# A change to a kernel

A Trainium2 kernel in raw Bass. Each change is traced through the code before it is run; then its result is given, and at the end why.

## The inputs

From the reference program:

~~~python
D_MODEL = 1024
BATCH = 1
SEQ = 512
DEPTH = 2
GRID_W = 64
CTX_LEN = 256
EPS = 1e-6
LRU_WIDTH = D_MODEL // 2
LRU_BLOCKS = 8
LRU_BLOCK_W = LRU_WIDTH // LRU_BLOCKS
LRU_C = 8.0
CONV_W = 4
CONV_LEFT = 2
ATT_HEADS = 4
ATT_DH = 64
ATT_DV = 2 * ATT_DH
ATT_QK_W = ATT_HEADS * 2 * ATT_DH
ATT_WIDTH = ATT_HEADS * ATT_DV
Q_BLOCK = 128
ROPE_BASE = 10000.0
EVEN_IN = 2 * LRU_WIDTH + 2 * ATT_QK_W + ATT_WIDTH
EVEN_MIX = LRU_WIDTH + ATT_WIDTH
S5_GROUP = 16
S5_GROUPS = D_MODEL // S5_GROUP
S5_STATE = 64
S5_CHUNK = 128
N_EXPERTS = 64
TOP_K = 6
D_EXPERT = 256
ROUTED_SCALE = 2.5
MOE_BLOCK = 128
kernel_name = 'hybrid_rglru_diffattn_s5_moe_prefix_dit'
~~~

The reference program's inputs, by name, type and shape:

~~~text
x: float32 [1, 512, 1024]
c: float32 [1, 1024]
ctx: float32 [1, 256, 1024]
c_ctx: float32 [1024]
mod_w: float32 [2, 1024, 6144]
mod_b: float32 [2, 6144]
norm1_g: float32 [2, 1024]
norm2_g: float32 [2, 1024]
ar_w_in: float32 [1, 1024, 2560]
ar_w_out: float32 [1, 1024, 1024]
lru_conv_w: float32 [1, 4, 512]
lru_conv_b: float32 [1, 512]
lru_lam: float32 [1, 2, 512]
lru_r_w: float32 [1, 2, 8, 64, 64]
lru_r_b: float32 [1, 2, 512]
lru_i_w: float32 [1, 2, 8, 64, 64]
lru_i_b: float32 [1, 2, 512]
attn_q_g: float32 [1, 64]
attn_k_g: float32 [1, 64]
attn_lam_q1: float32 [1, 64]
attn_lam_k1: float32 [1, 64]
attn_lam_q2: float32 [1, 64]
attn_lam_k2: float32 [1, 64]
attn_subln_g: float32 [1, 128]
s5_a_re: float32 [1, 2, 64, 64]
s5_a_im: float32 [1, 2, 64, 64]
s5_log_step: float32 [1, 2, 64, 64]
s5_b_re: float32 [1, 2, 64, 64, 16]
s5_b_im: float32 [1, 2, 64, 64, 16]
s5_c_re: float32 [1, 2, 64, 16, 64]
s5_c_im: float32 [1, 2, 64, 16, 64]
s5_d: float32 [1, 1024]
s5_glu_w: float32 [1, 1024, 2048]
s5_glu_b: float32 [1, 2048]
router_w: float32 [2, 1024, 64]
router_bias: float32 [2, 64]
exp_w_gate: float32 [2, 64, 1024, 256]
exp_w_up: float32 [2, 64, 1024, 256]
exp_w_down: float32 [2, 64, 256, 1024]
sh_w_gate: float32 [2, 1024, 256]
sh_w_up: float32 [2, 1024, 256]
sh_w_down: float32 [2, 256, 1024]
~~~

## The kernel

This version passes the check below. Parts that the changes do not touch are left out, as marked.

~~~python
import math
from contextlib import ExitStack
import numpy as np
import concourse.bass as bass
from concourse import mybir
F32, BF16, I32, U32 = mybir.dt.float32, mybir.dt.bfloat16, mybir.dt.int32, mybir.dt.uint32
ALU = mybir.AluOpType
ACT = mybir.ActivationFunctionType
AX = mybir.AxisListType
P = 128
D = 1024
KD = D // P
# ... lines 13 to 23 left out
        self.eng, self.sem, self.n = eng, sem, 0
# ... lines 25 to 38 left out
LAT, CTX = 512, 256
NTOK = LAT + CTX
NL, NT0 = LAT // P, NTOK // P
LRU, LF = 512, 4
DH, DV, NH = 64, 128, 4
XLAT, XCTX = 0, LAT + 3
XPAD = LAT + CTX + 6
def mixer0(nc, io, st):
    x, QK, ident, modc = st['x'], st['rows'], st['ident'], st['modc']
    ctx = ExitStack()
    with nc.cleanup_on_exit(), ctx:
        def sb(name, shape, dt=F32):
            return ctx.enter_context(nc.sbuf_tensor(f"{name}_a", shape, dt))
        def sem(name):
            return nc.alloc_semaphore(f"{name}_a")
        hT = sb("hT", [P, KD, NTOK])
        qT, kT = hT[:, 0:NH, :], hT[:, NH:2 * NH, :]
        W = sb("W", [P, 2, KD, 512])
        w_out = W[:].rearrange("p a k (two n) -> p (a k two n)", two=1).rearrange("p (k n) -> p k n", n=D)
        o = QK[:, 0:3, :].rearrange("p t d -> p (t d)").rearrange("p (t h d) -> p t h d", h=NH, d=DV)
        ybT = QK[:, 3:6, :].rearrange("p t d -> p (t d)").rearrange("p (h n) -> p h n", n=NTOK)
        V = sb("V", [P, NT0, NH * DV])
# ... lines 61 to 65 left out
        R, I, A, T = (RIAT[:, j] for j in range(4))
# ... lines 67 to 88 left out
        ps = ctx.enter_context(nc.psum_tensor("ps_a", [P, 8 * 512], F32))
# ... lines 90 to 93 left out
        w_in = [sem(f"w_in{b}") for b in range(2)]
# ... lines 95 to 99 left out
        S = {n: sem(n) for n in names.split()}
# ... lines 101 to 103 left out
        UNITS = [(t, h) for t in range(NT0) for h in range(NH)]
# ... lines 105 to 153 left out
        def _(act):
# ... lines 155 to 177 left out
            def lru(r):
                d, fp = ROUNDS[r]
                for j in range(2):
                    for ri, dst in enumerate((R, I)):
# ... lines 182 to 186 left out
                        act.activation(dst[:, j, :], bank(lru_bank(n), NTOK), ACT.Sigmoid,
                                       bias=pcol[:, f, 7 + 2 * ri + d:8 + 2 * ri + d]).then_inc(S['sig_done'], 1)
# ... lines 189 to 199 left out
            def token_tiles(c):
                for t in range(NT0):
                    n = c * NT0 + t
                    act.wait_ge(S['tm_mm'], n + 1)
                    dst = QK[:, t, c * 512:(c + 1) * 512] if c < 2 else V[:, t, :]
# ... lines 205 to 224 left out
            def exps(u):
                t, _ = UNITS[u]
                k0 = key0(t)
# ... lines 228 to 252 left out
        def _(dve):
# ... lines 254 to 273 left out
            for f in range(LF):
                dve.wait_ge(S['xa_done'], 2 * f + 2)
                src, dst = xa[:, f % 2, :], xc[:, f, 0:XPAD - 3]
# ... lines 277 to 284 left out
            def lru(r):
# ... lines 286 to 299 left out
                dst = hs[:, fs, :] if d == 0 else T
# ... lines 301 to 316 left out
            def norm_rope(c):
                for t in range(NT0):
                    dve.wait_ge(S['tm_done'], c * NT0 + t + 1)
                    src = QK[:, t, c * 512:(c + 1) * 512]
# ... lines 321 to 328 left out
            def finish_rope(c):
                dve.wait_ge(S['qsd_done'], c + 1)
                for t in range(NT0):
                    src = QK[:, t, c * 512:(c + 1) * 512].rearrange("p (h e) -> p h e", e=DH)
# ... lines 333 to 335 left out
                for t in range(NT0):
                    src = QK[:, t, c * 512:(c + 1) * 512].rearrange("p (h e) -> p h e", e=DH)
# ... lines 338 to 382 left out
            def maxes(u):
                k0 = key0(UNITS[u][0])
# ... lines 385 to 398 left out
            for u, (t, h) in enumerate(UNITS):
                k0, b = key0(t), u % 2
# ... lines 401 to 435 left out
        def _(pe):
# ... lines 437 to 564 left out
            def project(t, branch):
                for n in range(2):
                    for k in range(LF * branch, LF * branch + LF):
                        rows = gate[:, k, t * P:(t + 1) * P] if k < LF else ybT[:, k - LF, t * P:(t + 1) * P]
# ... lines 569 to 600 left out
def moe_blocks(nc, io, st, layer, n_tok, ctx_tiles):
# ... lines 602 to 615 left out
    with nc.cleanup_on_exit(), ctx:
        def sb(name, shape, dt=F32):
            return ctx.enter_context(nc.sbuf_tensor(f"{name}_l{layer}", shape, dt))
        def sem(name):
            return nc.alloc_semaphore(f"{name}_l{layer}")
# ... lines 621 to 624 left out
        ident = sb("ident", [P, P])
# ... lines 626 to 672 left out
        ss = sb("ss", [P, NT])
# ... lines 674 to 677 left out
        acc, acc1 = (slots[0][k][:, 0:NT * D].rearrange("p (t d) -> p t d", t=NT) for k in range(2))
# ... lines 679 to 697 left out
        S = [{n: sem(f"{n}_{s}") for n in
              ("onehot_done gate_sum id_sum idx_mm idx_done pool_go xT_mm xT_done gu_mm silu_done hid_done hidT_mm hidT_done y_mm y_done").split()}
             for s in "wn"]
# ... lines 701 to 707 left out
        W, N = S
# ... lines 709 to 711 left out
        def count(eng, kind):
            at = 4 * kind + 2
            return eng.value_load(table[0:1, at:at + 1], min_val=0, max_val=(most_wide, NE)[kind])
# ... lines 715 to 726 left out
        def _(sp):
# ... lines 728 to 755 left out
            def load_down(kind, slot, i):
                e = expert(sp, kind, i)
                rows = ("e (p k) n -> p (e k) n", "e (k p) n -> p (e k) n")[kind]
# ... lines 759 to 895 left out
        def _(act):
# ... lines 897 to 924 left out
            rows = {'w0': [0, 0], 'w1': [0, 1], 'n': [0, None]}
# ... lines 926 to 1155 left out
        def _(pe):
# ... lines 1157 to 1209 left out
            def pick(kind, i):
# ... lines 1211 to 1216 left out
            def rows_wide(b, half):
                rows = xg_w[b % 3][:].rearrange("p (a c k) -> p a k c", a=2, k=KD // 2)
# ... lines 1219 to 1221 left out
            def rows_narrow(b):
                rows = xg_n[b % 3][:].rearrange("p (c k) -> p k c", k=KD // 2)
# ... lines 1224 to 1330 left out
SG, SI, SP_, SL = 64, 16, 64, 8
NQ = SL + 1
GB = 8
TWO_PI = 2.0 * math.pi
PI_PARTS = (6.28125, float(np.float32(TWO_PI - 6.28125)),
# ... lines 1336 to 1354 stand in the diff
    ctx = ExitStack()
    with nc.cleanup_on_exit(), ctx:
        def sb(name, shape, dt=F32):
            return ctx.enter_context(nc.sbuf_tensor(f"{name}_p", shape, dt))
# ... lines 1359 to 1372 stand in the diff
        C = sb("C", [P, 2, SG, SI])
        B = sb("B", [P, 2, SG, SI])
        Bb = sb("Bb", [P, 2, SG, SI])
        Bd = [B, ccraw[:].rearrange("p a t d n -> p (a t d n)").rearrange("p (a g j) -> p a g j", a=2, g=SG)]
        N = sb("N", [P, 2, NQ, SG])
# ... lines 1378 to 1386 stand in the diff
        KT = [sb(f"KT{b}", [P, 15 * SI]) for b in range(2)]
# ... lines 1388 to 1430 stand in the diff
        @block.gpsimd
        def _(pool):
            pool.memset(ident[:], 0.0).then_inc(S['id0'], 1)
            pool.wait_ge(S['id0'], 1)
# ... lines 1435 to 1446 stand in the diff
                               ALU.mult).then_inc(S['dd_done'], 1)
            pool.wait_ge(S['dd_done'], 1)
            pool.wait_ge(S['c_mm'], 2)
            pool.memset(Bd[1][0:64], 0.0).then_inc(S['bd_done'], 1)
            pool.wait_ge(S['bb_done'], 1)
# ... lines 1452 to 1488 stand in the diff
                g0 = n * GB
                if n == 0:
                    act.wait_ge(S['bb_done'], 1)
# ... lines 1492 to 1498 stand in the diff
                    if n:
                        act.wait_ge(rt_out[half], 16 * n)
                        act.wait_ge(kt_out[half], 16 * n)
                    act.activation(RT[half][:], pR[:].rearrange("p (g t c) -> p g t c", g=4, t=2), ACT.Copy).then_inc(S['rt_done'], 1)
# ... lines 1503 to 1505 left out
                    for g in range(4):
                        act.activation(KT[half][32 * g:32 * g + SI, :], pK[32 * g:32 * g + SI, 0:15 * SI], ACT.Copy).then_inc(S['kt_done'], 1)
                    act.wait_ge(S['rt_done'], at + 1)
                    act.dma_start(io['s5_r'][:, at], RT[half][:].rearrange("p g t c -> p (g t c)")).then_inc(rt_out[half], 16)
                    act.wait_ge(S['kt_done'], 4 * (at + 1))
                    act.dma_start(io['s5_kt'][g0 + 4 * half:g0 + 4 * half + 4].rearrange("g j c -> (g j) c"), KT[half][:])                       .then_inc(kt_out[half], 16)
# ... lines 1512 to 1519 stand in the diff
                act.wait_ge(kt_out[b], 16 * NB)
        @block.vector
        def _(dve):
# ... lines 1523 to 1526 left out
            dve.wait_ge(S['id1'], 1)
            dve.tensor_copy(pick[:], ident[:, 0:2 * MOD_N].rearrange("p (n o) -> p n o", o=1).to_broadcast([P, 2 * MOD_N, 2]))\
               .then_inc(S['pick_done'], 1)
            dve.wait_ge(S['par_mm'], 1)
            dve.tensor_copy(par[:], pR[:, 0:3 * SG].rearrange("p (j g) -> p j g", j=3)).then_inc(S['par_done'], 1)
            dve.wait_ge(S['par_done'], 1)
# ... lines 1533 to 1535 left out
            dve.wait_ge(S['step_done'], 1)
# ... lines 1537 to 1556 left out
            dve.sem_inc(S['ang_done'], 1)
# ... lines 1558 to 1581 left out
            for k in range(2, NQ):
# ... lines 1583 to 1586 left out
                done(dve.tensor_tensor(v[:, 15], N[:, 1, k - 1], one_re, ALU.mult))
# ... lines 1588 to 1594 stand in the diff
            done(dve.tensor_tensor(tB, B[:, 1], qim, ALU.mult))
            done(dve.tensor_tensor(Bb[:, 1], B[:, 1], qre, ALU.mult))
# ... lines 1597 to 1601 left out
            dve.tensor_tensor(Bb[:, 1], Bb[:, 1], tB, ALU.add).then_inc(S['bb_done'], 1)
# ... lines 1603 to 1607 left out
            for part in range(2):
                done(dve.tensor_copy(L8[:, 0, part], N[:, 0, SL]))
                done(dve.tensor_scalar(L8[:, 1, part], N[:, 1, SL], -1.0 if part else 1.0, None, ALU.mult))
            done.wait()
            dve.sem_inc(S['pw_done'], 1)
# ... lines 1613 to 1619 stand in the diff
                    dve.reciprocal(ss[:], ss[:]).then_inc(S['var_done'], 1)
                    dve.wait_ge(S['small_in'], 48)
# ... lines 1622 to 1631 stand in the diff
                for part in range(2):
                    for m, dst in enumerate((Rt, Rm)):
                        slots = Pw[:, m if part == 0 else 1 - m, SL:0:-1, g]
                        dve.tensor_tensor(dst[h][:, part], slots.rearrange("p k (g o) -> p g k o", o=1).to_broadcast([P, GB, SL, SI]),
                                          Bb[:, m, g, :].rearrange("p g (o j) -> p g o j", o=1).to_broadcast([P, GB, SL, SI]),
                                          ALU.mult).then_inc(S['rm_done'], 1)
                if b >= 2:
# ... lines 1639 to 1658 stand in the diff
            pe.wait_ge(S['a_in'], 48)
# ... lines 1660 to 1682 stand in the diff
                    at = 2 * n + half
                    if at == 0:
                        pe.wait_ge(S['c_copied'], 2)
# ... lines 1686 to 1701 left out
                    if at == 0:
                        pe.wait_ge(S['dd_done'], 1)
# ... lines 1704 to 1711 stand in the diff
                            for g in range(4):
                                pe.matmul(pK[32 * g:32 * g + SI, 7 * SI:8 * SI], ident[:, 0:SI], Dd[:, n * GB + 4 * half + g, :],
                                          start=False, stop=False, skip_group_check=True)
                    last.then_inc(S['kt_mm'], 1)
def s5_mixer(nc, io, st):
    NCL, NCC = 64, 32
    NCK = NCL + NCC
    x, cT = st['x'], st['cT']
    xin = io['x_mid']
    ctx = ExitStack()
    with nc.cleanup_on_exit(), ctx:
        def sb(name, shape, dt=F32):
            return ctx.enter_context(nc.sbuf_tensor(f"{name}_s", shape, dt))
        def sem(name):
            return nc.alloc_semaphore(f"{name}_s")
        XS = sb("XS", [P, SL * D])
        X = XS[0:NCK].rearrange("p (t d) -> p t d", t=SL)
        SV = XS[:].rearrange("p (a g c) -> p a g c", a=2, g=SG)
        t1, t2 = (XS[:, j * 2048:(j + 1) * 2048].rearrange("p (n a g) -> p n a g", a=2, g=SG) for j in range(2))
        UV = sb("UV", [P, (NCK * SG) + NCK * 2 * SG])
        U = UV[:, 0:NCK * SG].rearrange("p (g c) -> p g c", c=NCK)
# ... lines 1733 to 1735 left out
        ZU = sb("ZU", [P, 2, SG * NCL])
        Xn = ZU[0:NCK].rearrange("p a n -> p (a n)").rearrange("p (g t j) -> p g t j", t=SL, j=SI)
# ... lines 1738 to 1744 stand in the diff
        lam = sb("lam", [P, 5, 2, 2, SG])
        sqr = sb("sqr", [P, 2, 2, SG])
        ss = sb("ss", [NCK, SL])
# ... lines 1748 to 1757 stand in the diff
                 "uT_mm u_mul u_done v_mm va_done vd_done powers rec t_mm sf_done sb_done o_mm z_done "
                 "zT_mm zt_act zt_dve glu_mm sg_pre sg_done out_used chain bias_zero bias_in pick_done mod_mm row_done glu_in0 glu_in1")
        S = {n: sem(n) for n in names.split()}
        x_in = [sem(f"x_in{j}") for j in range(4)]
        r_in = [sem(f"r_in{b}") for b in range(3)]
# ... lines 1763 to 1774 stand in the diff
                sp.dma_start(X[:, 2 * j:2 * j + 2, :], xin.rearrange("(c t) d -> c t d", t=SL)[:, 2 * j:2 * j + 2, :])\
                  .then_inc(x_in[j], 16)
            for s in range(2):
                sp.dma_start(vec[:, 2 * s:2 * s + 2], io['modrow'][1, s, 0:2 * D].rearrange("(a g j) -> g a j", a=2, j=SI)).then_inc(S['vec_in'], 16)
            sp.dma_start(vec[:, 4], io['norm1_g'][1].rearrange("(g j) -> g j", j=SI)).then_inc(S['vec_in'], 16)
            sp.dma_start(lam[:, 0].rearrange("p a b g -> p (a b g)"), io['s5_l8']).then_inc(S['l8_in'], 16)
# ... lines 1781 to 1797 stand in the diff
                                 xin[0:LAT].rearrange("(c t) d -> t c d", t=SL)[2 * m + hh]).then_inc(S['xres_in'], 16)
            sp.dma_start(gb, io['s5_glu_b'].to_broadcast([P, 2 * D])).then_inc(S['gb_in'], 16)
            gw = io['s5_glu_w'][0].rearrange("(k p) n -> p k n", k=KD)
            def glu_half(n):
                for half in range(2):
                    c = half * D + n * 512
# ... lines 1804 to 1817 stand in the diff
        def _(pool):
            pool.memset(ident[:], 0.0).then_inc(S['id0'], 1)
            pool.wait_ge(S['id0'], 1)
            pool.affine_select(out=ident[:], in_=ident[:], compare_op=ALU.not_equal, fill=1.0, base=0,
                               pattern=[[-1, P]], channel_multiplier=1).then_inc(S['id1'], 1)
            for j in range(4):
                pool.wait_ge(x_in[j], 16)
            pool.wait_ge(S['xn_done'], SL)
            pool.memset(bias, 0.0).then_inc(S['bias_zero'], 1)
            pool.wait_ge(S['id1'], 1)
# ... lines 1828 to 1837 left out
        def _(act):
            for s in range(SL):
# ... lines 1840 to 1843 left out
                act.activation(UV[0:NCK, 0:D], X[:, s, :], ACT.Square,
                               accum_out=ss[:, s:s + 1]).then_inc(S['sq_done'], 1)
            act.wait_ge(S['var_done'], 1)
            act.activation(ss[:], ss[:], ACT.Sqrt).then_inc(S['sd_done'], 1)
            for hb in range(NHB):
                act.wait_ge(S['v_mm'], hb + 1)
                src = ps[0:64, (hb % 4) * 1024:(hb % 4 + 1) * 1024].rearrange("p (g e) -> p g e", g=4)[:, :, 0:2 * NCK]\
                    .rearrange("p g (a c) -> p g a c", a=2)
                gs = slice(4 * hb, 4 * hb + 4)
                act.activation(VH[0:64, NCC:NCK, :, gs].rearrange("p c a g -> p g a c"), src[:, :, :, 0:NCL], ACT.Copy).then_inc(S['va_done'], 1)
                act.activation(VH[0:64, 0:NCC, :, gs].rearrange("p c a g -> p g a c"), src[:, :, :, NCL:NCK], ACT.Copy).then_inc(S['va_done'], 1)
            def states(b):
                g = slice(b * GB, (b + 1) * GB)
                act.activation(SV[0:64, :, g, :], VH[0:64, NCC - 1:NCK - 1, :, g].rearrange("p c a g -> p a g c"),
                               ACT.Copy).then_inc(S['sf_done'], 1)
            def gelu(b):
                act.wait_ge(S['o_mm'], b + 1)
                act.activation(Z[:, b, :].rearrange("p (t q i) -> p q t i", t=SL, q=4),
                               ps[:, b * 512:(b + 1) * 512].rearrange("p (q t i) -> p q t i", q=4, t=SL), ACT.Gelu_apprx_tanh).then_inc(S['z_done'], 1)
# ... lines 1863 to 1878 stand in the diff
            for b in range(NB):
# ... lines 1880 to 1884 left out
            turned(NB - 1)
# ... lines 1886 to 1893 stand in the diff
            for _ in range(20):
# ... lines 1895 to 1925 left out
            for j in range(4):
                dve.wait_ge(S['uT_mm'], j + 1)
                src = ps[:, (j % 2) * 2048:(j % 2 + 1) * 2048].rearrange("p (b e) -> p b e", b=4)[:, :, 0:4 * NCK]\
                    .rearrange("p b (g c) -> p b g c", g=4)
                dst = U[:, j * 16:(j + 1) * 16, :].rearrange("p (b g) c -> p b g c", b=4)
# ... lines 1931 to 1937 left out
            for hb in range(NHB):
                dve.wait_ge(S['v_mm'], hb + 1)
                src = ps[64:P, (hb % 4) * 1024:(hb % 4 + 1) * 1024].rearrange("p (g e) -> p g e", g=4)[:, :, 0:2 * NCK]\
# ... lines 1941 to 1975 left out
            def states(b):
                g = slice(b * GB, (b + 1) * GB)
                dve.tensor_copy(SV[64:P, :, g, :], VH[64:P, NCK - 2:NCC - 2:-1, :, g].rearrange("p c a g -> p a g c"))\
                   .then_inc(S['sb_done'], 1)
# ... lines 1980 to 1986 stand in the diff
                turned(b)
# ... lines 1988 to 2007 left out
        def _(pe):
# ... lines 2009 to 2038 left out
            def out_of(b, h, q):
                return ps[64 * h:64 * h + 64, b * 512 + q * P:b * 512 + (q + 1) * P]
            def modulation(n):
                if n == 0:
# ... lines 2043 to 2054 stand in the diff
                for q in range(4):
                    for h in range(2):
# ... lines 2057 to 2061 left out
            def from_states(b):
                pe.wait_ge(w_in[b % 2], 16 * (b // 2 + 1))
                pe.wait_ge(S['sf_done'], b + 1)
                pe.wait_ge(S['sb_done'], b + 1)
                for q in range(4):
# ... lines 2067 to 2074 stand in the diff
                pe.wait_ge(S['z_done'], b + 1)
                rows = Z[:, b, :].rearrange("p (t e) -> p t e", t=SL)
# ... lines 2077 to 2102 left out
def program(nc, io, out):
    def dram(name, shape, dt=F32):
        return nc.dram_tensor(name, shape, dt).ap()
    with ExitStack() as ctx:
        x = ctx.enter_context(nc.sbuf_tensor("x", [P, NT0, D], F32))
# ... lines 2108 to 2114 stand in the diff
        moe_h, table = dram('moe_h', (NTOK, D)), dram('item_table', (P, 8), I32)
        moe_acc = [dram(f'moe_acc{k}', (NTOK, D)) for k in range(2)]
# ... lines 2117 to 2137 left out
    arrays, io = {}, {}
    for name, a in inputs.items():
        arrays[f"in_{name}"] = np.ascontiguousarray(a)
        io[name] = nc.dram_tensor(f"in_{name}", a.shape, F32, kind="ExternalInput").ap()
# ... lines 2142 to 2145 left out
~~~

## The check

Each version is built for the chip and then run in the instruction-level simulator with its race detector on. The run must end, and the outputs must be finite and agree with the reference within bounds. A version can fail by a data race, a semaphore race, a deadlock, NaN or inf, wrong values, a read of memory that it has not written, or a refusal by the build. The simulator fills memory that was never written with NaN and refuses most reads of bytes that still belong to an earlier tile.

## Change 1, to the kernel above

~~~diff
--- before.py
+++ after.py
@@ -1336,19 +1336,21 @@
             float(TWO_PI - 6.28125 - float(np.float32(TWO_PI - 6.28125))))
 PI_SAFE = 3.1415925
 ROUND = 1.5 * 2 ** 23
-MOD_N = 6 * D // 512
-MOD_EARLY = [(0, n) for n in range(MOD_N)] + [(1, n) for n in range(4)]
-MOD_LATE = [(1, n) for n in range(4, MOD_N)]
-def mod_weights(io, layer, n):
-    return io['mod_w'].rearrange("l (p k) n -> l p k n", k=KD)[layer, :, :, n * 512:(n + 1) * 512]
-def mod_product(pe, acc, layer, n, pick, bias, cT, w):
-    for j in range(4):
-        pe.matmul(acc[32 * j:32 * j + 2, 0:P], pick[:, layer * MOD_N + n, :], bias[:, j * P:(j + 1) * P], start=True, stop=False,
-                  skip_group_check=True)
-    for k in range(KD):
+MOD_N = 6
+MOD_EARLY = [(0, n) for n in range(MOD_N)] + [(1, n) for n in range(2)]
+MOD_LATE = [(1, n) for n in range(2, MOD_N)]
+HK = KD // 2
+def mod_weights(io, layer, n, half):
+    return io['mod_w'].rearrange("l (p k) n -> l p k n", k=KD)[layer, :, half * HK:(half + 1) * HK, n * D:(n + 1) * D]
+def mod_product(pe, acc, layer, n, half, pick, bias, cT, w):
+    if half == 0:
         for j in range(4):
-            last = pe.matmul(acc[32 * j:32 * j + 2, 0:P], cT[:, k, :], w[:, k, j * P:(j + 1) * P], start=False, stop=(k == KD - 1),
-                             skip_group_check=True)
+            pe.matmul(acc[32 * j:32 * j + 2, 0:256], pick[:, layer * MOD_N + n, :], bias[:, j * 256:(j + 1) * 256], start=True, stop=False,
+                      skip_group_check=True)
+    for k in range(HK):
+        for j in range(4):
+            last = pe.matmul(acc[32 * j:32 * j + 2, 0:256], cT[:, half * HK + k, :], w[:, k, j * 256:(j + 1) * 256],
+                             start=False, stop=(half == 1 and k == HK - 1), skip_group_check=True)
     return last
 def prepare(nc, io, st):
     x, rows, ident, modc, cT = (st[name] for name in ('x', 'rows', 'ident', 'modc', 'cT'))
@@ -1359,14 +1361,15 @@
         def sem(name):
             return nc.alloc_semaphore(f"{name}_p")
         craw = sb("craw", [P, 2, KD])
-        w = [sb(f"w{b}", [P, KD, 512]) for b in range(2)]
-        row = [sb(f"row{b}", [P, 128]) for b in range(3)]
-        bias = sb("bias", [P, 512])
+        w = [sb(f"w{b}", [P, HK, D]) for b in range(2)] + [rows[:, 0:HK, :]]
+        araw_row = sb("araw_row", [P, 512])
+        araw = araw_row[0:SG, 0:3 * 2 * SP_].rearrange("g (j d p) -> g j d p", j=3, d=2)
+        row = [araw_row[:, b * 256:(b + 1) * 256] for b in range(2)]
+        bias = sb("bias", [P, D])
         pick = sb("pick", [P, 2 * MOD_N, 2])
         gcol = sb("gcol", [P, KD])
         ss = sb("ss", [P, NT0])
         minus = sb("minus", [P, P])
-        araw = sb("araw", [SG, 3, 2, SP_])
         ccraw = sb("ccraw", [P, 2, 8, 2, SP_])
         par = sb("par", [P, 3, SG])
         v = sb("v", [P, 16, SG])
@@ -1378,9 +1381,10 @@
         Pw = sb("Pw", [P, 2, NQ, SG])
         L8 = sb("L8", [P, 2, 2, SG])
         Dd = sb("Dd", [P, SG, SI])
-        Wt = [sb(f"Wt{b}", [P, 2, GB, NQ, SI]) for b in range(2)]
-        Wm = sb("Wm", [P, 2, GB, NQ, SI])
-        tB = Wm[:].rearrange("p a g k i -> p (a g k i)")[:, 0:SG * SI].rearrange("p (g i) -> p g i", i=SI)
+        Wt = [sb(f"Wt{b}", [P, 2, NQ, GB, SI]) for b in range(2)]
+        Braw = [t[0:SG].rearrange("g a k b i -> g (a k b i)")[:, 0:2 * SP_ * SI] for t in Wt]
+        Wm = sb("Wm", [P, 2, NQ, GB, SI])
+        tB = Wm[:].rearrange("p a k g i -> p (a k g i)")[:, 0:SG * SI].rearrange("p (g i) -> p g i", i=SI)
         Rt = [sb(f"Rt{b}", [P, 2, GB, SL, SI]) for b in range(2)]
         Rm = [sb(f"Rm{b}", [P, 2, GB, SL, SI]) for b in range(2)]
         RT = [sb(f"RT{b}", [P, 4, 2, P]) for b in range(2)]
@@ -1388,43 +1392,52 @@
         acc = [ctx.enter_context(nc.psum_tensor(f"acc{b}_p", [P, 512], F32)) for b in range(3)]
         pR = ctx.enter_context(nc.psum_tensor("pR_p", [P, 1024], F32))
         pK = ctx.enter_context(nc.psum_tensor("pK_p", [P, 1024], F32))
-        names = ("d_in dd_done c_in c_done a_in cc_in b_in id0 id1 mm par_mm par_done c_mm c_copied step_done ang_done "
+        names = ("d_in dd_done c_in c_done a_in cc_in b_in b_mm b_done id0 id1 mm par_mm par_done c_mm c_copied step_done ang_done "
                  "sin_done exp_done bb_done bd_done pw_done l8_out w_done rm_done minus_done kt_zero rt_mm rt_done kt_mm kt_done "
                  "row_done bias_zero bias_in pick_done x_in sq_done var_done sd_done rows_done small_in modc_done chain")
         S = {n: sem(n) for n in names.split()}
-        w_in = [sem(f"w_in{b}") for b in range(2)]
-        row_out = [sem(f"row_out{b}") for b in range(3)]
+        w_in = [sem(f"w_in{b}") for b in range(3)]
+        row_out = [sem(f"row_out{b}") for b in range(2)]
         w_out = [sem(f"w_out{b}") for b in range(2)]
         rt_out = [sem(f"rt_out{b}") for b in range(2)]
         kt_out = [sem(f"kt_out{b}") for b in range(2)]
         block = ctx.enter_context(nc.Block())
-        NCH, NB = len(MOD_EARLY), SG // GB
-        HEAD = NCH - NB
-        ORDER = [('chunk', n) for n in range(HEAD)]
+        NU, NB = len(MOD_EARLY), SG // GB
+        NT_W = 2 * NU
+        THREE = 12
+        slot = [n % 3 if n < THREE else n % 2 for n in range(NT_W)]
+        uses = [slot[:n].count(slot[n]) for n in range(NT_W)]
+        freed = [max([m + 1 for m in range(n) if slot[m] == slot[n]], default=0) for n in range(NT_W)]
+        HEAD = 4
+        AFTER = (2, 2, 2, 2, 1, 1, 1, 1)
+        ORDER = [('tile', n) for n in range(HEAD)]
         for b in range(NB):
-            ORDER += [('batch', b), ('chunk', HEAD + b)]
+            ORDER += [('batch', b)] + [('tile', HEAD + sum(AFTER[:b]) + j) for j in range(AFTER[b])]
+        assert len(ORDER) == NT_W + NB
         @block.sync
         def _(sp):
             sp.dma_start(craw[:, 0, :], io['c'].rearrange("o (p k) -> (o p) k", k=KD)).then_inc(S['c_in'], 16)
             sp.dma_start(craw[:, 1, :], io['c_ctx'].rearrange("(p k) -> p k", k=KD)).then_inc(S['c_in'], 16)
             for j, n in enumerate(('s5_a_re', 's5_a_im', 's5_log_step')):
                 sp.dma_start(araw[:, j], io[n][0].rearrange("d g p -> g d p")).then_inc(S['a_in'], 16)
+            for part, n in enumerate(('s5_b_re', 's5_b_im')):
+                sp.dma_start(Braw[part].rearrange("g (d n) -> g d n", d=2), io[n][0].rearrange("d g p j -> g d (p j)")).then_inc(S['b_in'], 16)
             sp.dma_start(Dd[:].rearrange("p g i -> p (g i)"), io['s5_d'].to_broadcast([P, SG * SI])).then_inc(S['d_in'], 16)
             sp.dma_start(gcol[:], io['norm1_g'][0].rearrange("(p k) -> p k", k=KD)).then_inc(S['small_in'], 16)
-            for n, (layer, c) in enumerate(MOD_EARLY):
-                if n >= 2:
-                    sp.wait_ge(S['mm'], n - 1)
-                sp.dma_start(w[n % 2][:], mod_weights(io, layer, c)).then_inc(w_in[n % 2], 16)
+            for n in range(NT_W):
+                if freed[n]:
+                    sp.wait_ge(S['mm'], freed[n])
+                sp.dma_start(w[slot[n]][:], mod_weights(io, *MOD_EARLY[n // 2], n % 2)).then_inc(w_in[slot[n]], 16)
                 if n == 0:
                     sp.wait_ge(S['bias_zero'], 1)
-                    sp.dma_start(bias[0:2 * MOD_N, :], io['mod_b'].rearrange("l (n c) -> (l n) c", c=512)).then_inc(S['bias_in'], 16)
-                if n == HEAD - 1:
+                    sp.dma_start(bias[0:2 * MOD_N, :], io['mod_b'].rearrange("l (n c) -> (l n) c", c=D)).then_inc(S['bias_in'], 16)
+                if n == 4:
                     for t in range(NT0):
                         src = io['x'][0, t * P:(t + 1) * P, :] if t < NL else io['ctx'][0, (t - NL) * P:(t - NL + 1) * P, :]
                         sp.dma_start(x[:, t, :], src).then_inc(S['x_in'], 16)
-                if n == HEAD:
-                    for m in range(4):
-                        sp.wait_ge(row_out[m % 3], 64 * (m // 3 + 1))
+                if n == 9:
+                    for b in range(2):
+                        sp.wait_ge(row_out[b], 64)
                     for s in range(2):
                         sp.dma_start(modc[:, s], io['modrow'][0, s, 0:2 * D].rearrange("(j p k) -> p j k", j=2, k=KD))\
                           .then_inc(S['small_in'], 16)
@@ -1435,12 +1448,6 @@
             pool.affine_select(out=ident[:], in_=ident[:], compare_op=ALU.not_equal, fill=1.0, base=0,
                                pattern=[[-1, P]], channel_multiplier=1).then_inc(S['id1'], 1)
             pool.memset(bias[:], 0.0).then_inc(S['bias_zero'], 1)
-            for part, n in enumerate(('s5_c_re', 's5_c_im')):
-                for d in range(2):
-                    pool.dma_start(ccraw[:, part, :, d, :], io[n][0, d].rearrange("(t a) i p -> (a i) t p", a=8)).then_inc(S['cc_in'], 16)
-            for part, n in enumerate(('s5_b_re', 's5_b_im')):
-                for d in range(2):
-                    pool.dma_start(B[d * 64:d * 64 + 64, part], io[n][0, d].rearrange("g p j -> p g j")).then_inc(S['b_in'], 16)
             pool.wait_ge(S['d_in'], 16)
             pool.wait_ge(S['id1'], 1)
             pool.tensor_tensor(Dd[:], Dd[:], ident[:, 0:SI].rearrange("p (o i) -> p o i", o=1).to_broadcast([P, SG, SI]),
@@ -1452,37 +1459,45 @@
             pool.memset(Bd[0][64:P], 0.0).then_inc(S['bd_done'], 1)
         @block.scalar
         def _(act):
+            for part, n in enumerate(('s5_c_re', 's5_c_im')):
+                for d in range(2):
+                    act.dma_start(ccraw[:, part, :, d, :], io[n][0, d].rearrange("(t a) i p -> (a i) t p", a=8)).then_inc(S['cc_in'], 16)
             act.wait_ge(S['id1'], 1)
             act.activation(minus[:], ident[:], ACT.Copy, scale=-1.0).then_inc(S['minus_done'], 1)
             act.wait_ge(S['c_in'], 32)
             act.activation(cT[:], craw[:].rearrange("p s k -> p k s"), ACT.Silu).then_inc(S['c_done'], 1)
             act.wait_ge(S['par_done'], 1)
             act.activation(v[:, 0], par[:, 2], ACT.Exp).then_inc(S['step_done'], 1)
+            act.wait_ge(S['ang_done'], 1)
+            act.activation(v[:, 1], v[:, 1], ACT.Exp).then_inc(S['exp_done'], 1)
+            for j in (2, 3):
+                act.activation(v[:, j], v[:, j], ACT.Sin).then_inc(S['sin_done'], 1)
+            for part, src in enumerate((pR, pK)):
+                act.wait_ge(S['b_mm'], part + 1)
+                act.activation(B[:, part], src[:].rearrange("p (j g) -> p g j", j=SI), ACT.Copy).then_inc(S['b_done'], 1)
+            act.wait_ge(S['c_mm'], 2)
+            act.activation(C[:, 0], pR[:].rearrange("p (g i) -> p g i", i=SI), ACT.Copy).then_inc(S['c_copied'], 1)
+            act.activation(C[:, 1], pK[:].rearrange("p (g i) -> p g i", i=SI), ACT.Copy).then_inc(S['c_copied'], 1)
             for kind, n in ORDER:
-                if (kind, n) == ('chunk', 2):
-                    act.wait_ge(S['ang_done'], 1)
-                    act.activation(v[:, 1], v[:, 1], ACT.Exp).then_inc(S['exp_done'], 1)
-                    for j in (2, 3):
-                        act.activation(v[:, j], v[:, j], ACT.Sin).then_inc(S['sin_done'], 1)
-                    act.wait_ge(S['c_mm'], 2)
-                    act.activation(C[:, 0], pR[:].rearrange("p (g i) -> p g i", i=SI), ACT.Copy).then_inc(S['c_copied'], 1)
-                    act.activation(C[:, 1], pK[:].rearrange("p (g i) -> p g i", i=SI), ACT.Copy).then_inc(S['c_copied'], 1)
-                if kind == 'chunk':
+                if kind == 'tile':
+                    u = n // 2
+                    if n % 2 == 0:
+                        continue
                     act.wait_ge(S['mm'], n + 1)
-                    if n >= 3:
-                        act.wait_ge(row_out[n % 3], 64 * (n // 3))
+                    if u >= 2:
+                        act.wait_ge(row_out[u % 2], 64 * (u // 2))
                     for j in range(4):
-                        act.activation(row[n % 3][32 * j:32 * j + 2, :], acc[n % 3][32 * j:32 * j + 2, 0:P], ACT.Copy).then_inc(S['row_done'], 1)
-                    act.wait_ge(S['row_done'], 4 * (n + 1))
-                    layer, c = MOD_EARLY[n]
+                        act.activation(row[u % 2][32 * j:32 * j + 2, :], acc[u % 3][32 * j:32 * j + 2, 0:256], ACT.Copy).then_inc(S['row_done'], 1)
+                    act.wait_ge(S['row_done'], 4 * (u + 1))
+                    layer, c = MOD_EARLY[u]
                     for j in range(4):
-                        act.dma_start(io['modrow'][layer, :, c * 512 + j * P:c * 512 + (j + 1) * P], row[n % 3][32 * j:32 * j + 2, :])\
-                           .then_inc(row_out[n % 3], 16)
-                    if n == HEAD:
+                        act.dma_start(io['modrow'][layer, :, c * D + j * 256:c * D + (j + 1) * 256], row[u % 2][32 * j:32 * j + 2, :])\
+                           .then_inc(row_out[u % 2], 16)
+                    if n == THREE - 1:
                         for t in range(NT0):
                             act.wait_ge(S['x_in'], 16 * NT0)
                             act.activation(rows[:, t, :], x[:, t, :], ACT.Square, accum_out=ss[:, t:t + 1]).then_inc(S['sq_done'], 1)
-                    if n == HEAD + 4:
+                    if n == NT_W - 1:
                         act.wait_ge(S['var_done'], 1)
                         act.activation(ss[:], ss[:], ACT.Sqrt).then_inc(S['sd_done'], 1)
                     continue
@@ -1492,7 +1507,7 @@
                     for d in range(2):
                         act.activation(Bd[d][64 * d:64 * d + 64], Bb[64 * d:64 * d + 64], ACT.Copy).then_inc(S['bd_done'], 1)
                 act.wait_ge(S['w_done'], 2 * (n + 1))
-                act.dma_start(io['s5_w'][:, n], Wt[n % 2][:].rearrange("p a g k i -> p (a g k i)")).then_inc(w_out[n % 2], 16)
+                act.dma_start(io['s5_w'][:, n].rearrange("p (a e) -> p a e", a=2), Wt[n % 2][:, :, 0:SL].rearrange("p a k g i -> p a (k g i)")).then_inc(w_out[n % 2], 16)
                 for half in range(2):
                     at = 2 * n + half
                     act.wait_ge(S['rt_mm'], at + 1)
@@ -1512,8 +1527,8 @@
             act.wait_ge(S['pw_done'], 2)
             act.dma_start(io['s5_l8'], L8[:].rearrange("p a b g -> p (a b g)")).then_inc(S['l8_out'], 16)
             act.wait_ge(S['l8_out'], 16)
-            for m in range(3):
-                act.wait_ge(row_out[m], 64 * len(range(m, NCH, 3)))
+            for b in range(2):
+                act.wait_ge(row_out[b], 64 * (NU // 2))
             for b in range(2):
                 act.wait_ge(w_out[b], 16 * (NB // 2))
                 act.wait_ge(rt_out[b], 16 * NB)
@@ -1588,7 +1603,7 @@
                 done.wait()
                 done(dve.tensor_tensor(N[:, 0, k], v[:, 12], v[:, 13], ALU.subtract))
                 done(dve.tensor_tensor(N[:, 1, k], v[:, 14], v[:, 15], ALU.add))
-            dve.wait_ge(S['b_in'], 64)
+            dve.wait_ge(S['b_done'], 2)
             qre, qim = (v[:, j].rearrange("p (g o) -> p g o", o=1).to_broadcast([P, SG, SI]) for j in (8, 9))
             done.wait()
             done(dve.tensor_tensor(Bb[:, 0], B[:, 0], qre, ALU.mult))
@@ -1613,7 +1628,7 @@
             dve.wait_ge(S['c_copied'], 2)
             for b in range(NB):
                 h = b % 2
-                if b == 4:
+                if b == 7:
                     dve.wait_ge(S['sq_done'], NT0)
                     done(dve.tensor_scalar(ss[:], ss[:], 1.0 / D, EPS, ALU.mult, ALU.add))
                     done.wait()
@@ -1622,10 +1637,6 @@
                     for s in range(2):
                         dve.scalar_tensor_tensor(out=modc[:, s, 1, :], in0=modc[:, s, 1, :], scalar=1.0, in1=gcol[:],
                                                  op0=ALU.add, op1=ALU.mult).then_inc(S['modc_done'], 1)
-                if b == 6:
-                    dve.wait_ge(S['sd_done'], 1)
-                    for t in range(NT0):
-                        dve.tensor_scalar(rows[:, t, :], x[:, t, :], ss[:, t:t + 1], None, ALU.mult).then_inc(S['rows_done'], 1)
                 g = slice(b * GB, (b + 1) * GB)
                 if b >= 2:
                     dve.wait_ge(S['rt_mm'], 2 * (b - 1))
@@ -1639,20 +1650,23 @@
                     dve.wait_ge(w_out[h], 16 * (b // 2))
                     dve.wait_ge(S['kt_mm'], 2 * (b - 1))
                 def cb(part):
-                    return C[:, part, g, :].rearrange("p g (o i) -> p g o i", o=1).to_broadcast([P, GB, NQ, SI])
+                    return C[:, part, g, :].rearrange("p (o g) i -> p o g i", o=1).to_broadcast([P, NQ, GB, SI])
                 def pb(part):
-                    return Pw[:, part, :, g].rearrange("p k (g o) -> p g k o", o=1).to_broadcast([P, GB, NQ, SI])
+                    return Pw[:, part, :, g].rearrange("p k (g o) -> p k g o", o=1).to_broadcast([P, NQ, GB, SI])
                 done(dve.tensor_tensor(Wt[h][:, 0], pb(0), cb(0), ALU.mult))
                 done(dve.tensor_tensor(Wm[:, 0], pb(1), cb(1), ALU.mult))
                 done(dve.tensor_tensor(Wt[h][:, 1], pb(1), cb(0), ALU.mult))
                 done(dve.tensor_tensor(Wm[:, 1], pb(0), cb(1), ALU.mult))
                 done.wait()
-                flat = [Wt[h][:, part].rearrange("p g k i -> p (g k i)") for part in range(2)]
-                mflat = [Wm[:, part].rearrange("p g k i -> p (g k i)") for part in range(2)]
+                flat = [Wt[h][:, part].rearrange("p k g i -> p (k g i)") for part in range(2)]
+                mflat = [Wm[:, part].rearrange("p k g i -> p (k g i)") for part in range(2)]
                 dve.tensor_tensor(flat[0], flat[0], mflat[0], ALU.subtract).then_inc(S['w_done'], 1)
                 dve.scalar_tensor_tensor(out=flat[1], in0=flat[1], scalar=-1.0, in1=mflat[1], op0=ALU.mult,
                                          op1=ALU.subtract).then_inc(S['w_done'], 1)
                 dve.wait_ge(S['w_done'], 2 * (b + 1))
+                dve.wait_ge(S['sd_done'], 1)
+                for t in range(NT0):
+                    dve.tensor_scalar(rows[:, t, :], x[:, t, :], ss[:, t:t + 1], None, ALU.mult).then_inc(S['rows_done'], 1)
         @block.tensor
         def _(pe):
             pe.wait_ge(S['id1'], 1)
@@ -1660,23 +1674,29 @@
             for j in range(3):
                 last = pe.transpose(pR[:, j * SG:(j + 1) * SG], araw[:, j].rearrange("g d p -> g (d p)"), ident[0:SG, 0:SG])
             last.then_inc(S['par_mm'], 1)
+            pe.wait_ge(S['par_done'], 1)
+            for part, dst in enumerate((pR, pK)):
+                pe.wait_ge(S['b_in'], 32)
+                for j in range(SI):
+                    last = pe.transpose(dst[:, j * SG:(j + 1) * SG], Braw[part].rearrange("g (n j) -> g j n", j=SI)[:, j], ident[0:SG, 0:SG])
+                last.then_inc(S['b_mm'], 1)
+            pe.wait_ge(S['cc_in'], 64)
+            pe.wait_ge(S['b_done'], 2)
+            for part, dst in enumerate((pR, pK)):
+                for t in range(8):
+                    last = pe.transpose(dst[:, t * P:(t + 1) * P], ccraw[:, part, t].rearrange("a d p -> a (d p)"), ident[:])
+                last.then_inc(S['c_mm'], 1)
             pe.wait_ge(S['c_done'], 1)
             for kind, n in ORDER:
-                if (kind, n) == ('chunk', 2):
-                    pe.wait_ge(S['cc_in'], 64)
-                    pe.wait_ge(S['par_done'], 1)
-                    for part, dst in enumerate((pR, pK)):
-                        for t in range(8):
-                            last = pe.transpose(dst[:, t * P:(t + 1) * P], ccraw[:, part, t].rearrange("a d p -> a (d p)"), ident[:])
-                        last.then_inc(S['c_mm'], 1)
-                if kind == 'chunk':
+                if kind == 'tile':
+                    u = n // 2
                     if n == 0:
                         pe.wait_ge(S['pick_done'], 1)
                         pe.wait_ge(S['bias_in'], 16)
-                    pe.wait_ge(w_in[n % 2], 16 * (n // 2 + 1))
-                    if n >= 3:
-                        pe.wait_ge(S['row_done'], 4 * (n - 2))
-                    mod_product(pe, acc[n % 3], *MOD_EARLY[n], pick, bias, cT, w[n % 2]).then_inc(S['mm'], 1)
+                    pe.wait_ge(w_in[slot[n]], 16 * (uses[n] + 1))
+                    if n % 2 == 0 and u >= 3:
+                        pe.wait_ge(S['row_done'], 4 * (u - 2))
+                    mod_product(pe, acc[u % 3], *MOD_EARLY[u], n % 2, pick, bias, cT, w[slot[n]]).then_inc(S['mm'], 1)
                     continue
                 h = n % 2
                 for half in range(2):
@@ -1704,8 +1724,8 @@
                     for d, k0, c0 in ((1, 1, 0), (0, 0, 7 * SI)):
                         for part in range(2):
                             for g in range(4):
-                                last = pe.matmul(pK[32 * g:32 * g + SI, c0:c0 + SL * SI], Bd[d][:, part, n * GB + 4 * half + g, :],
-                                                 Wt[h][:, part, 4 * half + g, k0:k0 + SL, :].rearrange("p k i -> p (k i)"),
+                                last = pe.matmul(pK[32 * g:32 * g + SI, c0:c0 + SL * SI].rearrange("j (k i) -> j k i", k=SL), Bd[d][:, part, n * GB + 4 * half + g, :],
+                                                 Wt[h][:, part, k0:k0 + SL, 4 * half + g, :],
                                                  start=(d == 1 and part == 0), stop=(d == 0 and part == 1),
                                                  skip_group_check=True)
                         if d == 1:
@@ -1738,7 +1758,7 @@
         Z = ZU[:, 0].rearrange("p (b n) -> p b n", n=512)
         zT = ZU[:, 1].rearrange("p (k n) -> p k n", k=KD)
         Rb = [sb(f"Rb{b}", [P, 4, 2, P]) for b in range(3)]
-        Wb = [sb(f"Wb{b}", [P, 2, GB, NQ, SI]) for b in range(2)]
+        Wb = [sb(f"Wb{b}", [P, 2, SL, GB, SI]) for b in range(2)]
         Tb = [sb(f"Tb{b}", [P, GB, P]) for b in range(2)]
         vec = sb("vec", [SG, 5, SI])
         vcol = sb("vcol", [P, 5, SG])
@@ -1748,10 +1768,10 @@
         ident = sb("ident", [P, P])
         gb = x[:, NL:NL + 2, :].rearrange("p t d -> p (t d)")
         g1 = UV[:, KD * 2 * D:KD * 2 * D + D]
-        w = [ZU[:, b].rearrange("p (k n) -> p k n", k=KD) for b in range(2)]
-        bias = XS[:, 4096:4096 + 512]
-        pick = XS[:, 4608:4608 + 4 * MOD_N].rearrange("p (n s) -> p n s", s=2)
-        row = [Rb[2][:].rearrange("p g t c -> p (g t c)")[:, b * P:(b + 1) * P] for b in range(3)]
+        w = [ZU[:, b].rearrange("p (k n) -> p k n", k=HK) for b in range(2)]
+        bias = XS[:, 4096:4096 + D]
+        pick = XS[:, 5120:5120 + 4 * MOD_N].rearrange("p (n s) -> p n s", s=2)
+        row = [Rb[2][:].rearrange("p g t c -> p (g t c)")[:, b * 256:(b + 1) * 256] for b in range(2)]
         sv, sg = ([Rb[j][:].rearrange("p g t c -> p (g t c)")[:, b * 512:(b + 1) * 512] for b in range(2)] for j in range(2))
         ps = ctx.enter_context(nc.psum_tensor("ps_s", [P, 8 * 512], F32))
         names = ("xres_in vec_in l8_in gb_in id0 id1 sq_done var_done sd_done xn_done rep_done vec_mm vec_done "
@@ -1763,12 +1783,13 @@
         w_in = [sem(f"w_in{b}") for b in range(2)]
         t_in = [sem(f"t_in{b}") for b in range(2)]
         m_in = [sem(f"m_in{b}") for b in range(2)]
-        row_out = [sem(f"row_out{b}") for b in range(3)]
+        row_out = [sem(f"row_out{b}") for b in range(2)]
         block = ctx.enter_context(nc.Block())
         NHB, NB = SG // 4, SG // GB
         CTX_OPS, STEPS = 4 * 5, NCL - 1
         def mod_acc(n):
             return ps[:, (5 + n % 3) * 512:(6 + n % 3) * 512]
+        LATE = 2 * len(MOD_LATE)
         @block.sync
         def _(sp):
             for j in range(4):
@@ -1781,17 +1802,17 @@
             for hb in range(NHB):
                 if hb == 3:
                     sp.wait_ge(S['bias_zero'], 1)
-                    sp.dma_start(bias[0:2 * MOD_N], io['mod_b'].rearrange("l (n c) -> (l n) c", c=512)).then_inc(S['bias_in'], 16)
+                    sp.dma_start(bias[0:2 * MOD_N], io['mod_b'].rearrange("l (n c) -> (l n) c", c=D)).then_inc(S['bias_in'], 16)
                 if hb >= 3:
                     sp.wait_ge(S['v_mm'], hb - 2)
                 sp.dma_start(Rb[hb % 3][:].rearrange("p g t c -> p (g t c)"), io['s5_r'][:, hb]).then_inc(r_in[hb % 3], 16)
             for b in range(2):
-                sp.dma_start(Wb[b][:].rearrange("p a g k i -> p (a g k i)"), io['s5_w'][:, b]).then_inc(w_in[b], 16)
+                sp.dma_start(Wb[b][:].rearrange("p a k g i -> p (a k g i)"), io['s5_w'][:, b]).then_inc(w_in[b], 16)
             sp.wait_ge(S['uT_mm'], 4)
-            for n, (layer, c) in enumerate(MOD_LATE):
+            for n in range(LATE):
                 if n >= 2:
                     sp.wait_ge(S['mod_mm'], n - 1)
-                sp.dma_start(w[n % 2], mod_weights(io, layer, c)).then_inc(m_in[n % 2], 16)
+                sp.dma_start(w[n % 2], mod_weights(io, *MOD_LATE[n // 2], n % 2)).then_inc(m_in[n % 2], 16)
             for m in range(NL):
                 for hh in range(2):
                     sp.dma_start(x[hh * 64:hh * 64 + 64, m, :],
@@ -1804,14 +1825,13 @@
                     sp.dma_start(glu[:, :, c:c + 512], gw[:, :, c:c + 512]).then_inc(S[f'glu_in{n}'], 16)
             for b in range(2, NB):
                 sp.wait_ge(S['o_mm'], b - 1)
-                sp.dma_start(Wb[b % 2][:].rearrange("p a g k i -> p (a g k i)"), io['s5_w'][:, b]).then_inc(w_in[b % 2], 16)
+                sp.dma_start(Wb[b % 2][:].rearrange("p a k g i -> p (a k g i)"), io['s5_w'][:, b]).then_inc(w_in[b % 2], 16)
                 if b == 5:
                     sp.wait_ge(S['t_mm'], NB)
                     sp.wait_ge(S['sf_done'], NB)
                     sp.wait_ge(S['sb_done'], NB)
                     glu_half(0)
-            for b in range(2):
-                sp.wait_ge(row_out[b], 64)
+            sp.wait_ge(row_out[0], 64)
             sp.dma_start(g1, io['modrow'][1, 0:1, 2 * D:3 * D].to_broadcast([P, D])).then_inc(S['gb_in'], 16)
             glu_half(1)
         @block.gpsimd
@@ -1863,16 +1883,16 @@
             def turned(b):
                 act.wait_ge(S['zT_mm'], b + 1)
                 act.activation(zT[:, b, :], ps[:, b * 512:(b + 1) * 512], ACT.Copy).then_inc(S['zt_act'], 1)
-            for n, (layer, c) in enumerate(MOD_LATE):
-                act.wait_ge(S['mod_mm'], n + 1)
-                if n >= 3:
-                    act.wait_ge(row_out[n % 3], 64 * (n // 3))
+            for u, (layer, c) in enumerate(MOD_LATE):
+                act.wait_ge(S['mod_mm'], 2 * u + 2)
+                if u >= 2:
+                    act.wait_ge(row_out[u % 2], 64 * (u // 2))
                 for j in range(4):
-                    act.activation(row[n % 3][32 * j:32 * j + 2, :], mod_acc(n)[32 * j:32 * j + 2, 0:P], ACT.Copy).then_inc(S['row_done'], 1)
-                act.wait_ge(S['row_done'], 4 * (n + 1))
+                    act.activation(row[u % 2][32 * j:32 * j + 2, :], mod_acc(u)[32 * j:32 * j + 2, 0:256], ACT.Copy).then_inc(S['row_done'], 1)
+                act.wait_ge(S['row_done'], 4 * (u + 1))
                 for j in range(4):
-                    act.dma_start(io['modrow'][layer, :, c * 512 + j * P:c * 512 + (j + 1) * P], row[n % 3][32 * j:32 * j + 2, :])\
-                       .then_inc(row_out[n % 3], 16)
+                    act.dma_start(io['modrow'][layer, :, c * D + j * 256:c * D + (j + 1) * 256], row[u % 2][32 * j:32 * j + 2, :])\
+                       .then_inc(row_out[u % 2], 16)
             act.wait_ge(S['rec'], CTX_OPS + 4 * STEPS + 1)
             for b in range(3):
                 states(b)
@@ -1886,8 +1906,8 @@
             for u in range(8):
                 act.wait_ge(S['sg_pre'], u + 1)
                 act.activation(sg[u % 2], sg[u % 2], ACT.Sigmoid).then_inc(S['sg_done'], 1)
-            for m in range(3):
-                act.wait_ge(row_out[m], 64 * len(range(m, len(MOD_LATE), 3)))
+            for b in range(2):
+                act.wait_ge(row_out[b], 64 * (len(MOD_LATE) // 2))
         @block.vector
         def _(dve):
             done = Counter(dve, S['chain'])
@@ -1980,7 +2000,7 @@
             def turned(b):
                 dve.wait_ge(S['zT_mm'], b + 1)
                 dve.tensor_copy(zT[:, b, :], ps[:, b * 512:(b + 1) * 512]).then_inc(S['zt_dve'], 1)
-            dve.wait_ge(S['mod_mm'], len(MOD_LATE))
+            dve.wait_ge(S['mod_mm'], LATE)
             for b in range(NB):
                 states(b)
             for b in range(0, NB, 2):
@@ -2043,12 +2063,12 @@
                     pe.wait_ge(S['pick_done'], 1)
                     pe.wait_ge(S['bias_in'], 16)
                 pe.wait_ge(m_in[n % 2], 16 * (n // 2 + 1))
-                if n >= 3:
-                    pe.wait_ge(S['row_done'], 4 * (n - 2))
-                mod_product(pe, mod_acc(n), *MOD_LATE[n], pick, bias, cT, w[n % 2]).then_inc(S['mod_mm'], 1)
+                if n == 6:
+                    pe.wait_ge(S['row_done'], 4)
+                mod_product(pe, mod_acc(n // 2), *MOD_LATE[n // 2], n % 2, pick, bias, cT, w[n % 2]).then_inc(S['mod_mm'], 1)
             for b in range(NB):
                 if b == 5:
-                    for n in range(5, len(MOD_LATE)):
+                    for n in range(5, LATE):
                         modulation(n)
                     pe.wait_ge(S['row_done'], 4 * len(MOD_LATE))
                 pe.wait_ge(t_in[b % 2], 16 * SL * (b // 2 + 1))
@@ -2067,8 +2087,8 @@
                     for part in range(2):
                         for h in range(2):
                             g = 4 * h + q
-                            last = pe.matmul(out_of(b, h, q), SV[:, part, b * GB + g, :],
-                                             Wb[b % 2][:, part, g, 0:SL, :].rearrange("p k i -> p (k i)"),
+                            last = pe.matmul(out_of(b, h, q).rearrange("c (k i) -> c k i", k=SL), SV[:, part, b * GB + g, :],
+                                             Wb[b % 2][:, part, :, g, :],
                                              start=False, stop=(part == 1), skip_group_check=True)
                 last.then_inc(S['o_mm'], 1)
             def turn(b):
@@ -2108,7 +2128,7 @@
         cT = ctx.enter_context(nc.sbuf_tensor("cT", [P, KD, 2], F32))
         io['modrow'] = dram('modrow', (2, 2, 6 * D))
         io['s5_r'] = dram('s5_r', (P, SG // 4, 4 * 2 * P))
-        io['s5_w'] = dram('s5_w', (P, SG // GB, 2 * GB * NQ * SI))
+        io['s5_w'] = dram('s5_w', (P, SG // GB, 2 * SL * GB * SI))
         io['s5_kt'] = dram('s5_kt', (SG, 32, 15 * SI))
         io['s5_l8'] = dram('s5_l8', (P, 4 * SG))
         io['x_mid'] = dram('x_mid', (NTOK, D))
~~~

### Trace

1. Hunks in order.
- Constants and `mod_product`: MOD_N 12 to 6, weight tiles become half-K by D, 256 columns per matmul.
- `prepare` buffers: `w` gains a third slot in `rows[:, 0:HK, :]`; `araw` and `row` share `araw_row`; `bias` is [P, D].
- `Wt`/`Wm` become [part, NQ, GB, SI]; `Braw` views `Wt`; `tB` views `Wm`.
- Semaphores: `b_mm`, `b_done` added, three `w_in`, two `row_out`; `ORDER` holds 16 tiles and 8 batches.
- sync: `Braw` loads, `freed` waits, x load at n == 4, modc load at n == 9.
- gpsimd: c and b loads removed. scalar: c loads added, Exp/Sin, B and C copies moved before the loop, Square at tile 11, Sqrt at tile 15, `s5_w` store narrowed, tail waits.
- vector: `b_done` wait, variance block from b == 4 to b == 7, `rows` scaling moved from b == 6 to after the `w_done` wait, new `Wt` layout.
- tensor: B transposes, C transposes moved ahead, tile loop, `Wt` operand.
- `s5_mixer`: `Wb` shape, half tiles, `row`, `LATE`. `program`: `s5_w` size.

2. Tile schedule. `NU` = 8, `NT_W` = 16, `HEAD` = 4, AFTER sums to 12, so ORDER has 4 + 8 + 12 = 24 entries and the assert holds. Slots are 0,1,2 repeating for n < 12, then 0,1,0,1. `freed[3]` = 1, `freed[11]` = 9, `freed[12]` = 10 (tile 9), `freed[13]` = 11 (tile 10), `freed[14]` = 13. `uses[12]` = 4, so PE waits for 80 on `w_in[0]`; tiles 0, 3, 6, 9, 12 give exactly that. Each reload waits for the matmul that frees its slot.

3. Is `rows` as slot 2 overwritten early? Tiles 2, 5, 8, 11 use it. Square writes `rows` at `if n == THREE - 1`, after `act.wait_ge(S['mm'], n + 1)` with n = 11, so 12. Tile 11 is finished by then, and the tiles after it use slots 0 and 1.

4. `Braw` in `Wt`: 2048 of the 2304 elements of each partition, on 64 partitions. Loads count 32 on `b_in`, PE waits for 32. Each transpose takes [64, 128] into [128, 64] columns of pR or pK; 16 of them fill 1024 columns, none crossing a 512-column bank. Pool no longer writes B; ACT writes it after `b_mm`, and DVE waits for `b_done` at 2 before reading. `Wt` is first written in DVE batch 0, after that wait, which follows every transpose.

5. pR reuse: par transposes, `par_done`, B transposes, `b_done`, C transposes, `c_copied`. PE waits for `par_done` at 1 and `b_done` at 2; batch 0 waits for `c_copied` at 2. `row` over `araw`: ACT writes `row` after `mm` reaches 2, and PE issues tiles after the par transposes, whose result was waited for through `par_done`. The reuse is ordered.

6. Startup waits: ACT needs `ang_done` and `step_done`. DVE passes `id1`, `par_mm`, `par_done`, `step_done`; PE needs `par_done` before B. No cycle shows there. Lines inside 1533 to 1586 are left out, so only their printed waits are used.

7. The moved scaling on DVE. New lines follow the last context line of the batch body:
`dve.wait_ge(S['w_done'], 2 * (b + 1))`
`dve.wait_ge(S['sd_done'], 1)`
`for t in range(NT0):`
Are they after the loop, or inside it? They carry the same indentation as `flat = [...]` and as the `w_done` wait, which names `b`; that is the body of `for b in range(NB)`. No `if b == 7` guards them, while the removed version had `if b == 6:`. So they run on every trip, b = 0 first.

8. Who raises `sd_done` in `prepare`? One printed line: `act.activation(ss[:], ss[:], ACT.Sqrt).then_inc(S['sd_done'], 1)`, under `if n == NT_W - 1`, so after tile 15, and behind `act.wait_ge(S['var_done'], 1)`. `var_done` as ACT awaits it comes from `dve.reciprocal(ss[:], ss[:]).then_inc(S['var_done'], 1)` or a neighbour in the same block, now under `if b == 7`. Exactly which instruction precedes Sqrt is partly in lines left out, but that whole block sits in the DVE batch b == 7.

9. Run by hand. DVE b = 0: the `if b == 7` test fails; it makes Rt, Rm, then Wt, raises `w_done` to 2, passes its wait for 2, then waits for `sd_done` at 1 with value 0. VectorE takes its stream in order, so b = 1 and b = 7 are not reached.
ACT: tiles 0 to 3, batch 0 (`w_done` 2 is met), tiles 4 and 5, then batch 1, where `act.wait_ge(S['w_done'], 2 * (n + 1))` asks for 4, and the value stays 2. It can never reach tile 15.
PE: tiles 0 to 5, so `mm` = 6, then batch 1 needs the products of DVE batch 1. The sync queue at n = 9 has `freed[9]` = 7 and waits for `mm` at 7.
The cycle is DVE b = 0 on `sd_done`, ACT tile 15 on DVE batches 1 to 7 and on `var_done`, and that on DVE b = 7.

10. Could an outside increment break it? `sd_done` in `s5_mixer` is another semaphore, named with suffix `_s`, and that block runs later. Even a met wait at b = 0 would need ss from Square at tile 11, which lies after batch 3. The hang holds on every schedule.

11. Remaining places. PE operand `Wt[h][:, part, k0:k0 + SL, 4 * half + g, :]` steps partitions by dim 0 only, with later dims [8, 16], 128 columns into one bank; legal by the SBUF page of the Trainium skill. The `s5_w` store is 2 x 1024 elements per partition on both sides, matching the `2 * SL * GB * SI` tensor and `Wb`. SBUF changes by araw_row +512 bytes over araw, row -1536, bias +2048: +1024 bytes; the total cannot be formed.

12. `s5_mixer`: `LATE` = 8; tile 6 (unit 3) reuses the bank of unit 0 and waits for `row_done` at 4, which matches. `row_out[0]` at 64 covers unit 0, layer 1 n = 2, which is `2 * D:3 * D`, the `g1` read. Pick ends at 5120 + 24 in XS, past bias at 5120, no overlap. Nothing earlier than the hang turned up.

13. Weighing: the tile slots, aliases and shapes close on their waits. The unguarded `dve.wait_ge(S['sd_done'], 1)` in batch 0 waits on work that only batch 7 releases, in the first kernel part to run. The run is expected to stop with vector, scalar, tensor and sync engines waiting on each other; a build refusal is only a small possibility.

Verdict before the run: it deadlocks (chance of passing: 3 in 100).

### Result

The version deadlocked.

~~~text
DeadlockException: Deadlock detected!
simulate(): machine quiescent with 52 timeline(s) still parked — deadlock:
  core 0 I-1062: parked on SemWait { wait: SyncWait { sync_type: semaphore, id: 125, ant_name: Some("rm_done_p"), wait_mode: sem_ge_imm, wait_value: Some(8), wait_reg: None }, receive_overhead_ns: 29 }
  core 0 I-1829: parked on SemWait { wait: SyncWait { sync_type: semaphore, id: 96, ant_name: Some("barrier_Pool_Activation_PE_DVE_SP_gather"), wait_mode: sem_ge_imm, wait_value: Some(4), wait_reg: None }, receive_overhead_ns: 8 }
  core 0 I-201: parked on SemWait { wait: SyncWait { sync_type: semaphore, id: 124, ant_name: Some("w_done_p"), wait_mode: sem_ge_imm, wait_value: Some(4), wait_reg: None }, receive_overhead_ns: 4 }
[cut]
~~~

## Trying a fix

Step 9 found this fault. `w_done_p` at 4 is the scalar queue's batch 1 wait; `rm_done_p` at 8 is likely the tensor queue's. VectorE stops in batch 0 on `sd_done`. Other timelines are cut. Scaling belongs after the loop, once batch 7 feeds Sqrt.

~~~diff
--- before.py
+++ after.py
@@ -1665,7 +1665,8 @@
                                          op1=ALU.subtract).then_inc(S['w_done'], 1)
                 dve.wait_ge(S['w_done'], 2 * (b + 1))
-                dve.wait_ge(S['sd_done'], 1)
-                for t in range(NT0):
-                    dve.tensor_scalar(rows[:, t, :], x[:, t, :], ss[:, t:t + 1], None, ALU.mult).then_inc(S['rows_done'], 1)
+            dve.wait_ge(S['sd_done'], 1)
+            for t in range(NT0):
+                dve.tensor_scalar(rows[:, t, :], x[:, t, :], ss[:, t:t + 1], None, ALU.mult).then_inc(S['rows_done'], 1)
+            dve.wait_ge(S['rows_done'], NT0)
         @block.tensor
         def _(pe):
~~~

VectorE now makes all eight batches before it waits for `sd_done`. Batch 7 needs Square from tile 11, placed after batch 3, and its reciprocal releases Sqrt at tile 15. The six scalings then run once, and the added wait for 6 on `rows_done` covers their completion. No space changes. The remaining risk is a second fault in the new layouts or in `s5_mixer`, which the stop hid; the printed counts there close, so passing is likely. Chance of passing: 85 in 100.

The patched version passed the check.

The run confirms that the loop position was the fault, and the patch cures it; the patched version was not run on a chip. It keeps every other part of the change; the scaling now runs once, after the last batch. The need of the added `rows_done` wait is not shown. Assigning `rm_done_p` to the tensor queue remains a guess at a left-out line.

## Why change 1 failed

The deciding rule is that VectorE takes its stream in order, so a wait is never met when its release depends, directly or through other engines, on work later in the same stream. Before the change, `if b == 6:` protected these lines: the variance block ran at b == 4 and Sqrt at chunk `HEAD + 4`, right after batch 4. A chip would hang too, since the Trainium skill's page on debugging hangs names unsatisfiable semaphore waits as a cause; not run.

The trace in hindsight. The forecast was right; steps 7 to 9 decided it.

Step 1 lists the B copies on ACT as moved before the loop, but they are new. Step 6 is false in "ACT needs `ang_done` and `step_done`": ACT raises `step_done` after its wait for `par_done`, and DVE waits for it. Step 4 is false in "Pool no longer writes B": `Bd` begins with `B`, and `pool.memset(Bd[0][64:P], 0.0)` still writes it after `bb_done`. Step 11 is false in "+1024 bytes": it omits `pick`, which shrinks by 96 bytes, so the change is +928.

Step 13's "first kernel part to run" rests on left-out lines of `program`. Step 6 depends partly on left-out DVE lines, as it says. Step 8's "or a neighbour" was needless, and its "partly in lines left out" is false: the whole block is printed between the listing and the diff, and its reciprocal raises `var_done`.

The patched version passes with the rest of the change in place, so no other part of it fails this check.

To carry over. For each wait inside a loop, test the first trip that reaches it against the work that releases the increment, followed through the other engines. Where a move drops an `if b ==` guard, read the indentation to see whether the wait is still inside the loop.
